# A change to a kernel

A Trainium2 kernel in raw Bass. Each change is traced through the code before it is run; then its result is given, and at the end why.

## The inputs

From the reference program:

~~~python
D_MODEL = 1024
BATCH = 1
SEQ = 512
DEPTH = 1
DEC_BATCH = 1
DEC_SEQ = 32
PAST_LEN = 128
CHUNK = 64
Q_BLOCK = 128
H_A = 8
DH_A = 64
WA = H_A * DH_A
H_B = 8
DK_B = 64
DV_B = 128
QK_B = H_B * DK_B
V_B = H_B * DV_B
CONV_W = 4
CONV_DIM = 2 * QK_B + V_B
N_GROUPS = 4
EXPERTS_PER_GROUP = 8
N_EXPERTS = N_GROUPS * EXPERTS_PER_GROUP
TOP_K = 2
D_EXPERT = 512
MOE_BLOCK = 128
EPS = 1e-6
IN_SPLITS = (WA, WA, WA, H_A, QK_B, QK_B, V_B, H_B, H_B, V_B, D_MODEL, D_MODEL)
D_IN = 3 * WA + H_A + 2 * QK_B + V_B + 2 * H_B + V_B + 2 * D_MODEL
kernel_name = "fox_gdn_hier_moe_streaming_step"
_drawn_inputs = setup_inputs
def setup_inputs(seed: int = 0) -> dict:
    key = jax.random.key(seed)
    ks = jax.random.split(key, 32)
    f32 = jnp.float32
    L = DEPTH
    def nrm(k, shape, scale):
        return jax.random.normal(k, shape, f32) * scale
    def gain(k, shape):
        return 1.0 + 0.05 * jax.random.normal(k, shape, f32)
    dt = jnp.exp(jax.random.uniform(ks[13], (L, H_B), f32, math.log(0.001), math.log(0.1)))
    return {
        "x_prompt": nrm(ks[0], (BATCH, SEQ, D_MODEL), 1.0),
        "x_sample": nrm(ks[1], (DEC_BATCH, DEC_SEQ, D_MODEL), 1.0),
        "cache_fox_k": nrm(ks[2], (L, DEC_BATCH, PAST_LEN, H_A, DH_A), 1.0),
        "cache_fox_v": nrm(ks[3], (L, DEC_BATCH, PAST_LEN, H_A, DH_A), 1.0),
        "cache_fox_logf": jax.nn.log_sigmoid(1.0 + jax.random.normal(ks[4], (L, DEC_BATCH, PAST_LEN, H_A), f32)),
        "state_gdn": nrm(ks[5], (L, DEC_BATCH, H_B, DK_B, DV_B), 0.1),
        "state_gdn_conv": nrm(ks[6], (L, DEC_BATCH, CONV_W - 1, CONV_DIM), 1.0),
        "g_mix": gain(ks[7], (L, D_MODEL)),
        "w_in": nrm(ks[8], (L, D_MODEL, D_IN), D_MODEL ** -0.5),
        "b_f": 1.0 + 0.1 * jax.random.normal(ks[9], (L, H_A), f32),
        "g_qnorm": gain(ks[10], (L, DH_A)),
        "g_knorm": gain(ks[11], (L, DH_A)),
        "w_conv": nrm(ks[12], (L, CONV_W, CONV_DIM), CONV_W ** -0.5),
        "a_log": jnp.log(jax.random.uniform(ks[14], (L, H_B), f32, 1.0, 16.0)),
        "dt_bias": dt + jnp.log(-jnp.expm1(-dt)),
        "g_onorm": gain(ks[15], (L, DV_B)),
        "b_gate": nrm(ks[16], (L, 2 * D_MODEL), 0.1),
        "w_br_a": nrm(ks[17], (L, WA, D_MODEL), WA ** -0.5),
        "w_br_b": nrm(ks[18], (L, V_B, D_MODEL), V_B ** -0.5),
        "w_out": nrm(ks[19], (L, D_MODEL, D_MODEL), D_MODEL ** -0.5),
        "g_ffn": gain(ks[20], (L, D_MODEL)),
        "w_grp": nrm(ks[21], (L, D_MODEL, N_GROUPS), D_MODEL ** -0.5),
        "b_grp": nrm(ks[22], (L, N_GROUPS), 0.01),
        "w_exp": nrm(ks[23], (L, D_MODEL, N_EXPERTS), D_MODEL ** -0.5),
        "b_exp": nrm(ks[24], (L, N_EXPERTS), 0.01),
        "w_e1": nrm(ks[25], (L, N_EXPERTS, D_MODEL, D_EXPERT), D_MODEL ** -0.5),
        "w_e3": nrm(ks[26], (L, N_EXPERTS, D_MODEL, D_EXPERT), D_MODEL ** -0.5),
        "w_e2": nrm(ks[27], (L, N_EXPERTS, D_EXPERT, D_MODEL), D_EXPERT ** -0.5),
    }
def setup_inputs(seed=0):
    import zlib
    import numpy as np
    out = dict(_drawn_inputs(seed))
    spreads = {}
    factors = {'b_grp': 2.777, 'b_exp': 4.275}
    for name, (base, spread) in spreads.items():
        noise = np.random.default_rng([zlib.crc32(name.encode()), seed]).standard_normal(out[name].shape)
        drawn = base * np.exp(spread * noise) if base else spread * noise
        out[name] = __import__('jax').numpy.asarray(drawn.astype(out[name].dtype))
    for name, factor in factors.items():
        out[name] = (out[name] * factor).astype(out[name].dtype)
    return out
~~~

## The kernel

This version passes the check below. Parts that the changes do not touch are left out, as marked.

~~~python
from contextlib import ExitStack
import concourse.bass as bass
from concourse import mybir
DT = mybir.dt
F32, F32R, I32, U32 = DT.float32, DT.float32r, DT.int32, DT.uint32
ALU = mybir.AluOpType
ACT = mybir.ActivationFunctionType
AX = mybir.AxisListType
D = 1024
KD = D // 128
NS, NP = 32, 512
NT = NS + NP
HALF = NT // 2
TILES = [(0, NS)] + [(NS + 128 * i, 128) for i in range(NP // 128)]
# ... lines 15 to 21 left out
NE, GROUPS, PER_GROUP, FE = 32, 4, 8, 512
# ... lines 23 to 26 left out
RING = 3
# ... lines 28 to 31 left out
NEG = -1e30
# ... lines 33 to 47 left out
class Marks:
    def __init__(self, sem, names):
        self.sem, self.at, self.made = sem, {n: i + 1 for i, n in enumerate(names)}, 0
    def mark(self, ins, name):
        self.made += 1
        assert self.at[name] == self.made, (name, self.at[name], self.made)
        return ins.then_inc(self.sem, 1)
    def wait(self, eng, name):
        eng.wait_ge(self.sem, self.at[name])
class Chain:
    def __init__(self, eng, sem, start=0):
        self.eng, self.sem, self.n = eng, sem, start
# ... lines 60 to 63 left out
class Kernel:
    def __init__(self, nc, ins, outs):
        self.nc, self.i, self.o = nc, ins, outs
        self.top = ExitStack()
        self.live, self.at, self.filled = [], {}, {}
    def sb(self, name, shape, dt=F32, ctx=None, high=False):
        size = 4
        for n in shape[1:]:
            size *= n
        size = -(-size // 32) * 32
        low, top = -(-self.nc.sbuf_base // 32) * 32, self.nc.sbuf_top // 32 * 32
        at = top - size if high else low
        for a, b in sorted(self.live, reverse=high):
            if (at >= b) if high else (at + size <= a):
                break
            at = min(at, a - size) if high else max(at, b)
        assert low <= at <= top - size, (name, size, sorted(self.live))
        span = (at, at + size)
        self.live.append(span)
        (ctx or self.top).callback(self.live.remove, span)
        self.at[name] = at
        return self.nc.alloc_sbuf_tensor_at(name, shape, dt, offset=at)
    def over(self, name, shape, dt, of, skip=0):
        return self.nc.alloc_sbuf_tensor_at(name, shape, dt, offset=self.at[of] + skip)
    def within(self, name, shape, dt, of, room):
# ... lines 89 to 93 left out
        assert self.filled[of] <= room, (name, self.filled[of])
        return self.over(name, shape, dt, of, skip)
    def sem(self, name, ctx=None):
        s = self.nc.alloc_semaphore(name=name)
        if ctx is None:
            self.stage_sems.append(s)
        return s
    def run(self, part):
        self.stage_sems = []
        with ExitStack() as self.stage:
            part(self)
        self.nc.clear_and_free_semaphores(self.stage_sems)
        self.nc.all_engine_barrier()
    def marks(self, name, names):
        return Marks(self.sem(name), list(names))
    def chain(self, eng, which):
        c = self.chains.get(which)
        if c is None:
            c = self.chains[which] = Chain(eng, self.sem("own_" + which, self.top))
        c.eng = eng
        return c
def build(nc, ins, outs):
    k = Kernel(nc, ins, outs)
    k.chains = {}
    with k.top:
        for which in ("vector", "scalar"):
            k.chain(None, which)
# ... lines 121 to 126 stand in the diff
        scratch = lambda name, *shape: nc.dram_tensor("g_" + name, list(shape), F32).ap()
        k.p_inverse, k.p_flipped = scratch("p_inverse", 128, 1024), scratch("p_flipped", 128, 1024)
        k.s_blocks, k.s_inverse = scratch("s_blocks", H, 1024), scratch("s_inverse", H, 1024)
        k.mt_rows, k.at_rows = scratch("mt_rows", 128, 4 * H, 128), scratch("at_rows", 128, 4 * H, 128)
        k.vz = scratch("values_gates", 12, 128, NT)
        tail = k.top.enter_context(ExitStack())
        rows = k.top.enter_context(ExitStack())
        with ExitStack() as mixer:
# ... lines 135 to 138 left out
            conv_ctx = mixer.enter_context(ExitStack())
            k.conv_ctx = conv_ctx
            k.fox_ctx, k.triu_ctx = mixer.enter_context(ExitStack()), mixer.enter_context(ExitStack())
            with ExitStack() as k.stream_ctx:
# ... lines 143 to 156 left out
                k.first_stream = Stream(k, "cv", chunks, k.stream_ctx, emptier, k.top,
                                        lambda c, h: k.bank[h if c > NCC else 2 * (c % 2) + h],
                                        lambda c: c - 1 if c > NCC else c - 2)
                with ExitStack() as k.start_ctx:
                    k.run(start)
                    k.run(convolved_projections)
                k.run(delta_net)
                conv_ctx.close()
                k.ybh = k.sb("yb_hi", [128, H, NT], F32R, k.yb_ctx)
                k.ybl = k.over("yb_lo", [128, H, NT], F32R, "conv_v")
                k.rows["yb"] = (k.ybh, k.ybl)
                attention(k)
                k.yb_ctx.close()
                k.sb("late", [128, 2 * KD * NT + 2 * KD * 512], F32, tail)
                k.mp = k.over("mix_prompt", [128, 4, 2, KD, 128], F32R, "late", 0)
# ... lines 172 to 178 stand in the diff
def start(k):
    nc, i = k.nc, k.i
    k.head_ones = k.sb("head_ones", [128, 128], F32, k.mixer)
    k.triu = k.sb("triu", [128, 512], F32, k.triu_ctx)
# ... lines 183 to 203 left out
    filled, ints, done, early = (k.sem("const_" + n) for n in ("filled", "ints", "done", "early"))
    k.small_in, k.hist_in = k.sem("small_in", k.top), k.sem("hist_in", k.top)
    x_loaded = [k.sem(f"x_loaded{t}") for t in range(5)]
    gain, zeroed = k.sem("nt_gain"), k.sem("nt_zeroed")
    rms = k.sem("nt_rms")
    normed = k.sem("nt_normed")
    moved = k.sem("nt_moved")
    hi_done = k.sem("nt_hi")
    lo_done = k.sem("nt_lo")
    with nc.Block() as block:
        @block.vector
        def _(v):
# ... lines 216 to 218 left out
            nc.vector.memset(k.striu[:], 1.0).then_inc(early, 1)
# ... lines 220 to 231 left out
            def normalise(t):
                c0, n = TILES[t]
                v.wait_ge(rms, t + 1)
                c(nc.vector.reciprocal(rr[0:n, t:t + 1], rt[0:n, t:t + 1]))
                if t >= 2:
                    v.wait_ge(moved, t - 1)
                nc.vector.scalar_tensor_tensor(out=xn[0:n, t % 2, :], in0=x[0:n, t, :], scalar=rr[0:n, t:t + 1],
                                               in1=g_mix[0:n, :], op0=ALU.mult, op1=ALU.mult).then_inc(normed, 1)
            v.wait_ge(gain, 16)
# ... lines 241 to 252 left out
        def _(g):
            g.wait_ge(early, 1)
# ... lines 255 to 258 left out
            g.memset(k.first_stream.raw[:, 0], 0.0).then_inc(zeroed, 1)
# ... lines 260 to 262 left out
            g.affine_select(out=k.later_neg[:], in_=k.later_neg[:], compare_op=ALU.is_ge, fill=NEG, base=0,
                            pattern=[[1, 128]], channel_multiplier=-1).then_inc(done, 1)
            g.affine_select(out=k.causal_neg[:], in_=k.causal_neg[:], compare_op=ALU.is_ge, fill=NEG, base=0,
# ... lines 266 to 278 left out
        def _(sp):
            for t, (c0, n) in enumerate(TILES):
                src = i["x_sample"][0] if t == 0 else i["x_prompt"][0, 128 * (t - 1):128 * t, :]
                sp.dma_start(x[0:n, t, :], src).then_inc(x_loaded[t], 16)
                if t == 0:
                    sp.dma_start(g_mix[:], i["g_mix"].broadcast_to([128, D])).then_inc(gain, 16)
            sp.wait_ge(zeroed, 1)
# ... lines 286 to 289 left out
            with nc.allow_non_contiguous_dma(reason="small parameters"):
# ... lines 291 to 303 left out
                for dst, src in loads:
                    sp.dma_start(dst, src).then_inc(k.small_in, 16)
                k.small_loads = 16 * len(loads)
        @block.scalar
        def _(a):
            c = k.chain(a, "scalar")
            a.wait_ge(early, 1)
            def squares(t):
# ... lines 312 to 314 left out
                nc.scalar.activation(rt[0:n, t:t + 1], stat[0:n, 0, t:t + 1], ACT.Sqrt, bias=k.eps[0:n, :],
                                     scale=1.0 / D).then_inc(rms, 1)
            def high(t):
                c0, n = TILES[t]
                a.wait_ge(moved, t + 1)
# ... lines 320 to 334 left out
        def _(pe):
            pe.wait_ge(ints, 1)
            for t, (c0, n) in enumerate(TILES):
# ... lines 338 to 343 left out
                last.then_inc(moved, 1)
# ... lines 345 to 357 left out
class Stream:
# ... lines 359 to 374 left out
        before = sum(1 for j in range(c) if self.emptier[j] == self.emptier[c])
        eng.wait_ge(self.emptied_of(c), 2 * before + h + 1)
    def load(self, sp, c):
# ... lines 378 to 380 left out
        for dst0, src in srcs:
            w = src.shape[-1]
            sp.dma_start(self.raw[:, c % RAWS, 0:nk, dst0:dst0 + w], src).then_inc(self.loaded[c % RAWS], 16)
    def loads_of(self, c):
        return 16 * sum(len(self.chunks[j][0]) for j in range(c % RAWS, c + 1, RAWS))
    def ahead(self, a, c, h):
# ... lines 387 to 403 left out
    def part(self, pe, c, h, d):
# ... lines 405 to 410 left out
        cols = slice(h * HALF, (h + 1) * HALF)
# ... lines 412 to 427 left out
        self.parts, at = {}, 0
# ... lines 429 to 439 left out
def convolved_projections(k):
# ... lines 441 to 445 left out
    with ExitStack() as ctx:
# ... lines 447 to 455 left out
        logged, rows, turned, copied = (k.sem("sm_" + n) for n in ("logged", "rows", "turned", "copied"))
# ... lines 457 to 468 left out
        with nc.Block() as block:
            @block.sync
            def _(sp):
# ... lines 472 to 479 left out
                sp.wait_ge(copied, 1)
# ... lines 481 to 492 left out
            def _(pe):
                for d in range(KD):
                    s.part(pe, 0, 1, d)
                for c in range(NCC):
                    s.product(pe, c + 1)
                    if c == 4:
# ... lines 499 to 502 left out
                        last.then_inc(turned, 1)
                    if c in group_at:
                        pe.wait_ge(copied, 1)
# ... lines 506 to 539 left out
            def _(v):
# ... lines 541 to 553 left out
                for c in range(NCC):
# ... lines 555 to 559 left out
                    if c == 5:
                        v.wait_ge(turned, 1)
                        c_(nc.vector.tensor_copy(k.smt[:, 1:5, :], k.bank[4][:, 0:384].rearrange("p (t m) -> p t m", t=4)))
                        nc.vector.tensor_copy(k.smt[0:NS, 0, :], k.bank[5][0:NS, 0:96]).then_inc(copied, 1)
# ... lines 564 to 581 left out
class Norms:
    def __init__(self, k, name, items, sq, rt, pairs):
        self.k, self.items, self.sq, self.rt, self.pairs = k, items, sq, rt, pairs
        self.nsq, self.nrt, self.npairs = sq.shape[1], rt.shape[1], len(pairs)
        self.squared, self.summed, self.logged, self.rooted, self.scaled = (
            k.sem(f"{name}_{n}") for n in ("squared", "summed", "logged", "rooted", "scaled"))
    def square(self, g, j):
# ... lines 589 to 592 left out
        self.k.nc.gpsimd.tensor_tensor(self.sq[:, j % self.nsq, :], T[:, c, :], T[:, c, :], ALU.mult).then_inc(self.squared, 1)
    def sums(self, pe, group):
        for j in group:
            pe.wait_ge(self.squared, j + 1)
# ... lines 597 to 634 left out
def delta_net(k):
# ... lines 636 to 652 left out
    with ExitStack() as ctx:
        sb = lambda name, shape, dt=F32: k.sb("g_" + name, shape, dt, ctx)
# ... lines 655 to 680 left out
        sem = lambda name: k.sem("g_" + name)
# ... lines 682 to 686 left out
        zeroed, unit, blocks_in, solved, flipped, back = (sem(n) for n in ("zeroed", "unit", "blocks_in", "solved", "flipped", "back"))
# ... lines 688 to 707 left out
        V, Ub, O, J = B[0:2], B[2], B[3:5], B[5]
        before, after = lambda t: S[:, (t + 1) % 2], lambda t: S[:, t % 2]
        cols = lambda t: slice(TILES[t][0], TILES[t][0] + TILES[t][1])
# ... lines 711 to 716 left out
        with nc.Block() as block:
            @block.sync
            def _(sp):
# ... lines 720 to 746 left out
                for r in range(1, 5):
                    for w, made, rows_out, gone in ((0, mt_m, k.mt_rows, mt_out), (1, at_m, k.at_rows, at_out)):
                        for a in A:
                            made.wait(sp, (r, a))
# ... lines 751 to 766 left out
                sp.wait_ge(zeroed, 2)
# ... lines 768 to 1028 left out
            def _(v):
# ... lines 1030 to 1053 left out
                for r in R:
                    w = width(r)
                    for a in A:
# ... lines 1057 to 1059 left out
                        for u in P4:
                            h, t, o = heads(r, a)[u], tiles(r)[u], slice(u * w, u * w + w)
                            dst = mts[:, h, :] if r == 0 else made_ring[:, 0, r % 2, a, u, :]
# ... lines 1063 to 1065 left out
                    for a in A:
# ... lines 1067 to 1069 left out
                        dst = ats[:, a::2, :] if r == 0 else made_ring[:, 1, r % 2, a]
# ... lines 1071 to 1086 left out
                def next_state(t):
# ... lines 1088 to 1090 left out
                    dst = after(t).rearrange("p u n -> p (u n)")
# ... lines 1092 to 1132 left out
            def _(s):
                act = nc.scalar.activation
                def keep(name):
                    for c, h in fill.halves(name):
# ... lines 1137 to 1140 left out
                        dst = k.fT[:, c - c0_, f] if i < 0 else stage[:, i % 2, f]
                        act(dst, s_.bank(c, h)[:, 0:HALF], ACT.Copy if i < 4 else ACT.Silu).then_inc(s_.emptied_of(c), 1)
# ... lines 1143 to 1237 left out
            def _(g):
# ... lines 1239 to 1250 left out
                gp.memset(Xs[:], 0.0).then_inc(zeroed, 1)
                gp.memset(Xt[:], 0.0).then_inc(zeroed, 1)
# ... lines 1253 to 1333 left out
def head_rows(k):
    nc, ctx = k.nc, k.stage
    s_, fT, vt, kTs = k.first_stream, k.fT, k.vt, k.kTs
    sb = lambda name, shape: k.sb("f1_" + name, shape, F32, ctx)
# ... lines 1338 to 1351 left out
    SK = PAST + NS
    with nc.Block() as block:
        @block.sync
        def _(sp):
# ... lines 1356 to 1361 left out
            for t, (c0, n) in enumerate(TILES):
                for what, src, sem, gone in (("k", kt[0:n, t % 2, :], kc, k_out[t % 2]), ("v", vt[0:n, t, :], vc, v_out)):
                    sp.wait_ge(sem, t + 1)
                    dst = k.o[what + ("_s" if t == 0 else "_p")][0, 0].rearrange("t h c -> t (h c)")
                    dst = dst if t == 0 else dst[128 * (t - 1):128 * t, :]
                    sp.dma_start(dst, src).then_inc(gone, 16)
# ... lines 1368 to 1380 left out
        def _(pe):
# ... lines 1382 to 1384 left out
            def turn(t, bank, src, turned, copied):
                c0, n = TILES[t]
                if t >= 2:
                    pe.wait_ge(copied, t - 1)
                for c in range(4):
                    last = nc.tensor.transpose(bank[t % 2][0:n, 128 * c:128 * c + 128], src[:, c, c0:c0 + n], k.ident[:])
                last.then_inc(turned, 1)
# ... lines 1392 to 1506 left out
def fox_heads(k):
# ... lines 1508 to 1512 left out
    SK = PAST + NS
# ... lines 1514 to 1520 left out
    sb = lambda name, shape, dt=F32: k.sb("f_" + name, shape, dt, ctx)
# ... lines 1522 to 1524 left out
    masked, bias, biasc, score, biased, probs, scaled, turned, turnedc, out, outh, outl = (
        k.sem("f_" + n) for n in ("masked", "bias", "biasc", "score", "biased", "probs", "scaled", "turned", "turnedc",
# ... lines 1527 to 1530 left out
    with nc.Block() as block:
        @block.gpsimd
        def _(g):
            def mask(j):
# ... lines 1535 to 1537 left out
                if 0 < t < 4:
                    g.wait_ge(biased, j)
# ... lines 1540 to 1556 left out
        def _(pe):
# ... lines 1558 to 1568 left out
            def scores(j):
# ... lines 1570 to 1572 left out
                if j >= 1:
                    pe.wait_ge(biased, j)
# ... lines 1575 to 1579 left out
            def turn(j):
# ... lines 1581 to 1588 left out
                last.then_inc(turned, 1)
# ... lines 1590 to 1616 left out
        def _(v):
# ... lines 1618 to 1628 left out
            def biases(j):
# ... lines 1630 to 1633 left out
                if j >= 2:
                    v.wait_ge(turned, j - 1)
                cols = slice(0, nk) if t == 0 else slice(SK, SK + nk)
                for a in A:
                    last = nc.vector.tensor_tensor_reduce(out=pr[0:n, j % 2, a, 0:nk], in0=S[a][0:n, 0:nk],
                                                          in1=ncb[0:n, p % 2, a, cols], scale=1.0, scalar=-3e38,
                                                          op0=ALU.add, op1=ALU.max, accum_out=st[0:n, 0, 2 * j + a:2 * j + a + 1])
                own(last)
                nc.vector.tensor_scalar(st[0:n, 1, 2 * j:2 * j + 2], st[0:n, 0, 2 * j:2 * j + 2], -1.0, None, ALU.mult)\
                    .then_inc(biased, 1)
# ... lines 1644 to 1668 left out
        def _(a):
            def keep(name):
                for c, h in fill.halves(name):
# ... lines 1672 to 1676 left out
                    s_.ahead(a, c, h)
            def spread(p, i):
                x, f = sides[i]
                a.wait_ge(bias, 4 * p + i + 1)
                if p >= 2 and i == 0:
                    a.wait_ge(biased, 5 * (p - 1))
                nc.scalar.activation(ncb[:, p % 2, x, f], Z[:, 0:f.stop - f.start], ACT.Copy).then_inc(biasc, 1)
            def exps(j):
                p, t = items[j]
                n, nk, blocks = sizes(t)
                a.wait_ge(biased, j + 1)
# ... lines 1688 to 1692 left out
            def copy(j):
                p, t = items[j]
                n, nk, blocks = sizes(t)
                a.wait_ge(turned, j + 1)
# ... lines 1697 to 1723 left out
def mixed_rows(k):
# ... lines 1725 to 1730 left out
    with nc.Block() as block:
        @block.sync
        def _(sp):
            for j in range(4):
# ... lines 1735 to 1744 stand in the diff
                        s_.split_lo(g, GA0 + 2 * c + x + LEAD)
                o.split_lo(g, c)
                if c >= 2:
                    o.split_lo(g, KD + c - 2)
# ... lines 1749 to 1758 left out
        def _(a):
            for c in range(KD):
# ... lines 1761 to 1763 left out
                for h in range(2):
                    keep_gate(k, a, g, h, ga[:, c % 2, :], c)
                    s_.ahead(a, g, h)
                o.split_hi(a, c)
                for h in range(2):
                    a.wait_ge(s_.half, 2 * (g + 1) + h + 1)
                    s_.ahead(a, g + 1, h)
# ... lines 1771 to 1795 left out
class OutStream:
    def __init__(self, k, ctx):
        self.k = k
        self.raw = k.over("o_raw", [128, KD, 512], F32, "late", 2 * 4 * KD * NT)
        self.wlo = k.over("o_lo", [128, KD, 512], F32R, "late", 2 * 4 * KD * NT)
        self.whi = k.over("o_hi", [128, KD, 512], F32R, "late", 2 * 4 * KD * NT + 4 * KD * 512)
# ... lines 1802 to 1807 left out
    def load(self, sp, j):
        if j >= KD:
            sp.wait_ge(self.used, j - KD + 1)
        src = self.k.i["w_out"][0, 128 * (j % KD):128 * (j % KD) + 128, 512 * (j // KD):512 * (j // KD) + 512]
        sp.dma_start(self.raw[:, j % KD, :], src).then_inc(self.loaded[j % KD], 16)
# ... lines 1813 to 1833 left out
        for d in chunks:
            if first:
                pe.wait_ge(self.lo, self.turn[KD + d] + 1)
            last = self.products(pe, bank, t, d, d == 0)
        return last
# ... lines 1839 to 1844 stand in the diff
    k.w1, k.w3, k.w2 = [], [], []
    k.w1_loaded, k.w3_loaded, k.w2_loaded = ([sem(f"{w}_loaded{s}") for s in range(n)]
                                             for w, n in (("w1", RING + 1), ("w3", RING + 1), ("w2", RING)))
    for s in range(2):
        k.w1.append(k.sb(f"e_w1_{s}", [128, KD, FE], F32, k.rings))
        k.w3.append(k.sb(f"e_w3_{s}", [128, KD, FE], F32, k.rings))
        k.w2.append(k.sb(f"e_w2_{s}", [128, FE // 128, D], F32, k.rings))
    s, size = 2, 4 * KD * FE
    k.w1.append(k.over(f"e_w1_{s}", [128, KD, FE], F32, "late", 0))
    k.w3.append(k.over(f"e_w3_{s}", [128, KD, FE], F32, "late", size))
    k.w2.append(k.over(f"e_w2_{s}", [128, FE // 128, D], F32, "late", 2 * size))
    k.w1.append(k.over("e_w1_3", [128, KD, FE], F32, "late", 3 * size))
# ... lines 1857 to 1863 stand in the diff
    k.nmore = k.sb("more_blocks", [1, 1], I32, ctx)
    k.wt = k.sb("token_weight", [128, 5, 2], F32, ctx)
    keep = lambda name, *dims: k.sb("c_" + name, [128] + list(dims), F32, ctx)
    k.lg, k.gm, k.em8, k.rank = keep("logits", 5, NL), keep("gmax", 5, 8), keep("emax", 5, 8), keep("rank", 2, 5)
    k.oh, k.iota, k.token, k.total = keep("oh", 2, 5, NE), keep("iota", NE), keep("token", 5), keep("total", NE)
    k.slots, k.half = keep("slots", 2 * SLOTS), keep("half", 2)
    k.last_tabled, k.cleared = sem("last_tabled"), sem("b_cleared")
    k.gain = k.sb("g_ffn_runs", [128, KD], F32, ctx)
    k.xn, k.xg = keep("xn", D), k.sb("b_rows", [128, RING, D // 2], F32, ctx)
    k.first_oh = k.over("c_first_oh", [128, 5, SLOTS], F32, "b_rows")
    k.sb("b_work", [128, D], F32, ctx)
    k.xT = k.over("b_xT", [128, KD, SLOTS], F32, "b_work")
    k.hm = k.over("b_hidden", [128, FE // 2], F32, "b_work", 4 * KD * SLOTS)
    k.hT = k.over("b_hiddenT", [128, 2, 128], F32, "b_work", 4 * KD * SLOTS + 2 * FE)
    k.xn_s = [k.over("c_xn_sample0", [128, D // 2], F32, "late", 16 * KD * FE),
# ... lines 1879 to 1893 stand in the diff
    return src[0, e] if isinstance(e, int) else src[0, bass.ds(e, 1)].rearrange("o r n -> (o r) n")
def load_weights(k, sp, name, tiles, loaded, e, slot):
    src = expert_matrix(k, name, e).rearrange("(p k) n -> p (k n)", p=128)
    sp.dma_start(tiles[slot][:].rearrange("p k n -> p (k n)"), src).then_inc(loaded[slot], 16)
def load_up(k, sp, e, slot):
    load_weights(k, sp, "w_e1", k.w1, k.w1_loaded, e, slot)
    load_weights(k, sp, "w_e3", k.w3, k.w3_loaded, e, slot)
def load_half(k, sp, name, tile, part, e, loaded):
    src = expert_matrix(k, name, e).rearrange("(p k) n -> p (k n)", p=128)
    half = slice(2048 * part, 2048 * part + 2048)
    sp.dma_start(tile[:].rearrange("p k n -> p (k n)")[:, half], src[:, half]).then_inc(loaded, 16)
def load_down_half(k, sp, e, slot, part, loaded):
    src = expert_matrix(k, "w_e2", e).rearrange("(a p b) n -> p a (b n)", a=2, p=128)
    sp.dma_start(k.w2[slot][:].rearrange("p (a b) n -> p a (b n)", a=2)[:, part], src[:, part]).then_inc(loaded, 16)
def load_down(k, sp, e, slot):
    src = expert_matrix(k, "w_e2", e).rearrange("(a p b) n -> p a (b n)", a=2, p=128)
    sp.dma_start(k.w2[slot][:].rearrange("p (a b) n -> p a (b n)", a=2), src).then_inc(k.w2_loaded[slot], 16)
def project_and_choose(k):
    nc, o = k.nc, k.out_stream
    V, T = nc.vector, k.early
    xn, xn_s, junk, xT = [k.xn, T("xn_odd", D)], k.xn_s, k.xn_s[1], [T(f"xT{m}", 4, 128) for m in range(3)]
    s0, s1, rt, rr = T("sum0", 5), T("sum1", 5), T("root", 5), T("rms", 5)
    iN, sN, token_i = T("iota_i", NE, dt=I32), T("slot_i", 2 * SLOTS, dt=I32), T("token_i", 5, dt=I32)
# ... lines 1917 to 1925 stand in the diff
    k.tabled = tabled = [k.sem(f"c_tabled{j}") for j in range(2)]
    placed = k.sem("c_placed")
    P, TA, TB, L, C, S = k.bank[0:2], k.bank[2], k.bank[3], k.bank[4:6], k.bank[6], k.bank[7]
    slot = lambda i: i % 2 if i < 4 else 2
    tiles = [(i, t, TILES[t][0], TILES[t][1]) for i, t in enumerate(ORDER)]
# ... lines 1931 to 1940 stand in the diff
        sp.wait_ge(projected, 2)
        load_weights(k, sp, "w_e1", k.w1, k.w1_loaded, 2, 2)
        sp.wait_ge(projected, 4)
        load_weights(k, sp, "w_e3", k.w3, k.w3_loaded, 2, 2)
        sp.wait_ge(projected, 5)
        load_down(k, sp, 2, 2)
        load_weights(k, sp, "w_e1", k.w1, k.w1_loaded, 3, 3)
        sp.wait_ge(k.normed, 5)
        sp.wait_ge(k.picked, 1)
# ... lines 1950 to 1957 stand in the diff
        g.iota(token_i[:], pattern=[[256, 5]], base=-256 - 2 * NT, channel_multiplier=2).then_inc(made, 1)
        g.wait_ge(made, 3)
        g.iota(token_i[:, 0:1], pattern=[[0, 1]], base=2 * NP - 2 * NT, channel_multiplier=2).then_inc(made, 1)
        for j in (2 * KD - 2, 2 * KD - 1):
# ... lines 1962 to 1967 left out
    def on_scalar(a):
        def move(i, n, h, bank):
            m = 2 * i + h
            a.wait_ge(turned, m + 1)
            if m >= 3:
                a.wait_ge(scored, m - 2)
            nc.scalar.activation(xT[m % 3][:, :, 0:n], bank[:, 0:4 * n].rearrange("p (k n) -> p k n", k=4), ACT.Copy)\
                .then_inc(moved, 1)
# ... lines 1976 to 1978 left out
        a.wait_ge(zeroed, 1)
        for i, t, c0, n in tiles:
            a.wait_ge(added0, i + 1)
            nc.scalar.activation(junk[0:n, :], k.x[0:n, t, 0:512], ACT.Square, accum_out=s0[0:n, t:t + 1]).then_inc(squared, 1)
            a.wait_ge(squared, i + 1)
        move(0, tiles[0][3], 0, TA)
        for s in range(1, RING):
            nc.scalar.activation(k.xg[:, s, :], k.striu[:, 0:1].broadcast_to([128, D // 2]), ACT.Copy).then_inc(k.cleared, 1)
        a.wait_ge(based, 1)
        for i, t, c0, n in tiles:
            if i >= 1:
                move(i, n, 0, TA)
            a.wait_ge(added1, i + 1)
            c(nc.scalar.activation(junk[0:n, :], k.x[0:n, t, 512:], ACT.Square, accum_out=s1[0:n, t:t + 1]))
            nc.scalar.activation(rt[0:n, t:t + 1], s1[0:n, t:t + 1], ACT.Sqrt, bias=s0[0:n, t:t + 1],
                                 scale=1.0 / D).then_inc(rms, 1)
# ... lines 1995 to 2010 left out
    def on_tensor(pe):
        def turn(i, t, n, h, bank):
            if h == 0:
                pe.wait_ge(added0, 5 if i == 0 else i + 1)
            else:
                pe.wait_ge(added1, i + 1)
            if i >= 1:
                pe.wait_ge(moved, 2 * i + h - 1)
# ... lines 2019 to 2021 left out
            last.then_inc(turned, 1)
        def score(i, n, h):
            pe.wait_ge(moved, 2 * i + h + 1)
            if h == 0:
                pe.wait_ge(weighed, 1)
                if i >= 2:
                    pe.wait_ge(biased, i - 1)
            for d in range(4):
                last = nc.tensor.matmul(L[i % 2][0:n, 0:NL], xT[(2 * i + h) % 3][:, d, 0:n], k.wr[:, 4 * h + d, :],
                                        start=(h == 0 and d == 0), stop=(h == 1 and d == 3))
            last.then_inc(scored, 1)
        def count(i, n):
            pe.wait_ge(chosen, i + 1)
            if i >= 1:
                pe.wait_ge(ranked, i)
                nc.tensor.matmul(C[0:n, 0:NE], k.ones[:, 0:n], run[:, i % 2, :], start=True, stop=False)
            nc.tensor.matmul(C[0:n, 0:NE], k.striu[0:n, 0:n], both[0:n, slot(i), :], start=(i == 0), stop=True).then_inc(counted, 1)
        def place(i, n):
            pe.wait_ge(ranked, i + 1)
            for j in range(2):
                at = 2 * NE * (i == 4) + NE * j
                last = nc.tensor.matmul(S[:, at:at + NE], r1[j][0:n, :], b1[0:n, j, :],
# ... lines 2044 to 2053 left out
        def project(i, chunks):
            if i >= 2:
                pe.wait_ge(added1, i - 1)
# ... lines 2057 to 2077 left out
        pe.wait_ge(chosen, 6)
        nc.tensor.matmul(L[1][:, 0:NE], k.ones[:], run[:, 1, :], start=True, stop=True).then_inc(counted, 1)
# ... lines 2080 to 2082 left out
    def on_vector(v):
        c = k.chain(v, "vector")
        V.memset(s0[:], 0.0).then_inc(zeroed, 1)
# ... lines 2086 to 2094 left out
        c(V.memset(run[:], 0.0))
        v.wait_ge(o.x_loaded, 32)
        for i, t, c0, n in tiles:
            V.tensor_tensor(k.x[0:n, t, 0:512], k.x[0:n, t, 0:512], k.bank[2 + t][0:n, :], ALU.add).then_inc(added0, 1)
        v.wait_ge(made, 4)
        V.tensor_copy(k.iota[:], iN[:])
# ... lines 2101 to 2107 stand in the diff
            t, n = tiles[i][1], tiles[i][3]
            if i >= 1:
                v.wait_ge(listed, i)
            for j in range(2):
                V.tensor_scalar(b1[0:n, j, :], k.oh[0:n, j, t, :], k.token[0:n, t:t + 1], None, ALU.mult)
# ... lines 2113 to 2125 left out
        for i, t, c0, n in tiles:
            rows = slice(0, n)
            v.wait_ge(projected, i + 1)
            V.tensor_tensor(k.x[rows, t, 512:], k.x[rows, t, 512:], P[i % 2][rows, :], ALU.add).then_inc(added1, 1)
            if i >= 1:
                ranks(i - 1)
            v.wait_ge(rms, i + 1)
            V.reciprocal(rr[rows, t:t + 1], rt[rows, t:t + 1]).then_inc(inverted, 1)
            v.wait_ge(inverted, i + 1)
            v.wait_ge(scored, 2 * i + 2)
            V.scalar_tensor_tensor(out=k.lg[rows, t, :], in0=L[i % 2][rows, 0:NL], scalar=rr[rows, t:t + 1],
                                   in1=k.br[rows, :], op0=ALU.mult, op1=ALU.add).then_inc(biased, 1)
            v.wait_ge(biased, i + 1)
# ... lines 2139 to 2141 left out
            c(V.tensor_scalar(pen[rows, :], k.iota[rows, 0:GROUPS], gf[rows, :], NEG, ALU.not_equal, ALU.mult))
            c(V.tensor_tensor(em[rows, :].rearrange("p (g e) -> p g e", g=GROUPS),
                              k.lg[rows, t, 8:].rearrange("p (g e) -> p g e", g=GROUPS),
                              pen[rows, :].unsqueeze(2).broadcast_to([n, GROUPS, PER_GROUP]), ALU.add))
# ... lines 2146 to 2151 left out
            V.tensor_tensor(both[rows, slot(i), :], k.oh[rows, 0, t, :], k.oh[rows, 1, t, :], ALU.add).then_inc(chosen, 1)
            v.wait_ge(chosen, i + 1)
            op = V.tensor_tensor(run[:, (i + 1) % 2, :], run[:, i % 2, :], both[:, slot(i), :], ALU.add)
            if i < 4:
                c(op)
            else:
                op.then_inc(chosen, 1)
# ... lines 2159 to 2169 left out
        V.scalar_tensor_tensor(out=k.idx[:, 0:NE], in0=sums[:, 0:NE], scalar=k.half[:, 0:1], in1=sums[:, NE:2 * NE],
                               op0=ALU.add, op1=ALU.add).then_inc(k.picked, 1)
    return on_sync, on_gpsimd, on_scalar, on_tensor, on_vector
def expert_blocks(k):
    nc = k.nc
    V = nc.vector
    FH, NF = FE // 2, FE // 128
    further = -(-NT // SLOTS)
    ctx = k.stage
    at = k.sb("b_index", [128, RING], I32, ctx)
    to = k.sb("b_target", [128, 1], I32, ctx)
# ... lines 2181 to 2183 left out
    y = k.over("b_y", [128, D // 2], F32, "late", 16 * KD * FE)
    T = lambda name, *dims: k.sb("m_" + name, [128] + list(dims), F32, ctx)
    which, second, target = T("sums", 2 * NE), T("second", NE), T("target", NE)
    gd, e2, gs, wa = T("gdiff", 5, GROUPS), T("e2", 5), T("gsum", 5), T("wa", 5)
    full, ov, oi, ob = T("full", further - 1), T("over", NE), T("cum", 2, NE), T("before", NE)
    obr, q, s_ = T("obr", 10), T("q", 10), T("s", 10)
    cmpq = k.over("m_cmpq", [128, 10, further - 1], F32, "c_xn")
    past = 4 * 5 * 2 * SLOTS
    cmpt = k.over("m_cmpt", [128, NE, further - 1], F32, "c_xn", past)
    tmp = k.over("m_tmp", [128, 10, NE], F32, "c_xn", past)
    blk, more, tv = T("blk", 10), T("more", 10), T("tokens", 2, 5)
    r1 = k.over("m_rank_oh", [128, 5, 2 * SLOTS], F32, "c_xn")
    last_oh = k.over("m_last_oh", [128, 5, 2 * SLOTS], F32, "c_xn")
    last_rows = k.over("m_last_rows", [128, 5, 128], F32, "e_w1_1")
    weigh = k.over("m_weigh", [128, 5, 128], F32, "c_xn")
    nothing = k.over("b_nothing", [128, D // 2], F32, "c_xn", 2 * D)
    ohw = T("last_weight", 2, 5)
    other = k.over("m_other", [128, 2 * SLOTS], F32, "c_xn", past)
    b1 = k.over("m_blk_oh", [128, 10, MORE], F32, "c_xn", past)
    cmpj, ejf = k.over("m_cmpj", [128, MORE, NE], F32, "c_xn"), T("ejf", MORE)
    names = ("index", "first", "up", "silu", "hidden", "hturned", "hcopied", "down", "out")
    turned, copied = k.turned, k.copied
# ... lines 2206 to 2208 left out
    blank, blanked, weighed, last_made, last_turned, last_kept, last_in, finished = (k.sem("m_" + n) for n in (
        "blank", "blanked", "weighed", "last_made", "last_turned", "last_kept", "last_in", "finished"))
# ... lines 2211 to 2218 left out
    def fetch(g, b, half, n, prev):
        wait(g, turned, prev + 1)
        nc.gpsimd.tensor_copy(at[:, half:half + 1], k.idx[:, bass.ds(b, 1)]).then_inc(index, 1)
        g.wait_ge(index, b + 1 - RING)
        nc.gpsimd.tensor_tensor(spare[:, 0:1], k.one[0:SLOTS, :], k.one[0:SLOTS, :], ALU.add)
        g.indirect_dma_start(out=xg[:, half, :], out_offset=None, in_=k.halves,
                             in_offset=bass.IndirectOffsetOnAxis(ap=at[:, half:half + 1], axis=0),
                             bounds_check=2 * NT - 1, oob_is_err=False).then_inc(gathered[half], 16)
        g.wait_ge(gathered[half], 16 * n + 16)
    def scatter(g, b, column):
        g.wait_ge(out, b + 1)
        nc.gpsimd.tensor_copy(to[:], k.dst[:, bass.ds(column, 1)]).then_inc(aimed, 1)
# ... lines 2231 to 2234 left out
    def turn(pe, b, half, n):
        pe.wait_ge(gathered[half], 16 * n + 16)
        pe.wait_ge(copied, 2 * b)
# ... lines 2238 to 2252 left out
    def products(pe, b, u, nu, d2, nd, half, m, own=False, ahead=None, halves=False):
        if own:
            turn(pe, b, half, m).then_inc(turned, 1)
        pe.wait_ge(copied, 2 * b + 1)
        wait(pe, hidden, b)
        for bank, w, loaded, made in ((1, k.w1, k.w1_loaded, first), (2, k.w3, k.w3_loaded, up)):
# ... lines 2259 to 2261 left out
            for d in range(KD):
                if bank == 1 and d == 4:
                    pe.wait_ge(copied, 2 * b + 2)
# ... lines 2265 to 2271 left out
            last.then_inc(made, 1)
        if ahead is not None:
            turn(pe, b + 1, *ahead).then_inc(turned, 1)
# ... lines 2275 to 2295 left out
    def columns(v, b, a):
        if a == 0:
            v.wait_ge(turned, b + 1)
            wait(v, up, b)
        f = slice(4 * a, 4 * a + 4)
        nc.vector.tensor_tensor(xT[:, f], X[a][:, 0:4 * SLOTS].rearrange("p (k s) -> p k s", k=4),
                                k.gain[:, f].unsqueeze(2).broadcast_to([128, 4, SLOTS]), ALU.mult).then_inc(copied, 1)
# ... lines 2303 to 2358 left out
    def on_sync(sp):
# ... lines 2360 to 2396 left out
        for m, t in enumerate(ORDER):
            c0, rows = TILES[t]
            sp.wait_ge(finished, 2 * m + 2)
            dst = k.o["y_s"][0] if t == 0 else k.o["y_p"][0, 128 * (t - 1):128 * t, :]
            sp.dma_start(dst, k.x[0:rows, t, :]).then_inc(summed, 16)
# ... lines 2402 to 2438 left out
    def on_tensor(pe):
# ... lines 2440 to 2455 left out
        turn_first().then_inc(turned, 1)
# ... lines 2457 to 2459 left out
        pe.wait_ge(weighed, 1)
# ... lines 2461 to 2479 left out
    def on_scalar(a):
# ... lines 2481 to 2484 left out
        def beside(b):
            if b == NE - 2:
# ... lines 2487 to 2492 left out
                last.then_inc(weighed, 1)
        run_blocks(a, scalar_part, beside)
    def on_vector(v):
# ... lines 2496 to 2579 left out
        aim(which, NE, k.dst[:, 0:NE]).then_inc(targets, 1)
# ... lines 2581 to 2656 left out
~~~

## The check

Each version is built for the chip and then run in the instruction-level simulator with its race detector on. The run must end, and the outputs must be finite and agree with the reference within bounds. A version can fail by a data race, a semaphore race, a deadlock, NaN or inf, wrong values, a read of memory that it has not written, or a refusal by the build. The simulator fills memory that was never written with NaN and refuses most reads of bytes that still belong to an earlier tile.

## Change 1, to the kernel above

~~~diff
--- before.py
+++ after.py
@@ -121,6 +121,7 @@
         k.gathered = [k.sem(f"b_gathered{s}", k.top) for s in range(RING)]
         k.got = [k.sem(f"y_got{m}", k.top) for m in range(10)]
         k.late = k.sem("late_stores", k.top)
+        k.router_padded, k.router_loaded = k.sem("router_padded", k.top), k.sem("router_loaded", k.top)
         k.bank = [k.top.enter_context(nc.psum_tensor(f"bank{b}", [128, 512], F32)) for b in range(8)]
         k.table = nc.dram_tensor("token_rows", [NT, D], F32).ap()
         k.ytok = nc.dram_tensor("choice_rows", [4 * NT, D // 2], F32).ap()
@@ -172,7 +173,9 @@
                 k.ms = k.over("mix_sample", [128, 2, KD, NS], F32R, "late", 4 * 2 * KD * NP)
                 k.out_stream = OutStream(k, tail)
                 k.x = k.sb("x_rows", [128, 5, D], F32, rows)
-                k.run(mixed_rows)
+                with ExitStack() as router:
+                    k.router_rows = k.sb("router_rows", [128, ROUTER], F32, router)
+                    k.run(mixed_rows)
         with ExitStack() as k.experts, ExitStack() as k.rings:
             expert_tensors(k)
             k.run(choices_and_experts)
@@ -1735,10 +1738,15 @@
                 o.load(sp, j)
             sp.dma_start(k.x[0:NS, 0, :], k.i["x_sample"][0]).then_inc(o.x_loaded, 16)
             sp.dma_start(k.x[:, 1:5, :], k.i["x_prompt"][0].rearrange("(t p) n -> p t n", p=128)).then_inc(o.x_loaded, 16)
+            sp.wait_ge(k.router_padded, 2)
+            load_router(k, sp)
             for j in range(4, 2 * KD - 2):
                 o.load(sp, j)
         @block.gpsimd
         def _(g):
+            wr, br, cols, runs = router_parts(k)
+            g.memset(wr, 0.0).then_inc(k.router_padded, 1)
+            g.memset(br, NEG).then_inc(k.router_padded, 1)
             for c in range(KD):
                 for x in range(2):
                     if GA0 + 2 * c + x + LEAD < len(s_.chunks):
@@ -1839,6 +1847,7 @@
 ORDER = [1, 2, 3, 4, 0]
 ROW0 = [NP] + [128 * t for t in range(4)]
 NL = 8 + NE
+ROUTER = KD * NL + NL + 2 * KD
 def expert_tensors(k):
     nc, ctx = k.nc, k.experts
     sem = lambda name: k.sem(name, ctx)
@@ -1857,7 +1866,7 @@
     k.w3.append(k.sb("e_w3_3", [128, KD, FE], F32, k.rings, high=True))
     k.halves = k.table.rearrange("t (two n) -> (t two) n", two=2)
     k.rest, k.begun, k.front = [sem(f"rest{i}") for i in range(3)], sem("b_begun"), [sem(f"front{i}") for i in range(2)]
-    k.router_loaded, k.turned, k.copied = (sem(n) for n in ("router_loaded", "b_turned", "b_copied"))
+    k.turned, k.copied = sem("b_turned"), sem("b_copied")
     k.idx = k.sb("slot_token", [128, NB], I32, ctx)
     k.dst = k.sb("slot_target", [128, NB], I32, ctx)
     k.eid = k.sb("more_expert", [1, MORE], I32, ctx)
@@ -1879,15 +1888,23 @@
               k.over("c_xn_sample1", [128, D // 2], F32, "b_work", 4 * KD * SLOTS)]
     k.joined = sem("b_joined")
     k.early = lambda name, *dims, dt=F32: k.within("c_" + name, [128] + list(dims), dt, "e_w3_3", size)
-    k.wr, k.br, k.gcol = k.early("w_router", KD, NL), k.early("b_router", NL), k.early("g_ffn_cols", KD)
+    k.wr, k.br = k.early("w_router", KD, NL), k.early("b_router", NL)
+    ahead = k.at["router_rows"] - k.at["e_w2_0"]
+    assert 0 <= ahead <= 4 * (KD * FE - ROUTER)
+    k.router_rows = k.over("c_router_rows", [128, ROUTER], F32, "e_w2_0", ahead)
+def router_parts(k):
+    at = (0, KD * NL, KD * NL + NL, KD * NL + NL + KD, ROUTER)
+    wr, br, cols, runs = (k.router_rows[:, a:b] for a, b in zip(at[:-1], at[1:]))
+    return wr.rearrange("p (k n) -> p k n", k=KD), br, cols, runs
 def load_router(k, sp):
+    wr, br, cols, runs = router_parts(k)
     with k.nc.allow_non_contiguous_dma(reason="router columns"):
-        for dst, src in ((k.wr[:, :, 0:GROUPS], k.i["w_grp"][0].rearrange("(k p) n -> p k n", p=128)),
-                         (k.wr[:, :, 8:], k.i["w_exp"][0].rearrange("(k p) n -> p k n", p=128)),
-                         (k.gcol[:], k.i["g_ffn"][0].rearrange("(k p) -> p k", p=128)),
-                         (k.br[:, 0:GROUPS], k.i["b_grp"].broadcast_to([128, GROUPS])),
-                         (k.br[:, 8:], k.i["b_exp"].broadcast_to([128, NE])),
-                         (k.gain[:], k.i["g_ffn"][0].rearrange("(p k) -> p k", k=KD))):
+        for dst, src in ((wr[:, :, 0:GROUPS], k.i["w_grp"][0].rearrange("(k p) n -> p k n", p=128)),
+                         (wr[:, :, 8:], k.i["w_exp"][0].rearrange("(k p) n -> p k n", p=128)),
+                         (cols, k.i["g_ffn"][0].rearrange("(k p) -> p k", p=128)),
+                         (br[:, 0:GROUPS], k.i["b_grp"].broadcast_to([128, GROUPS])),
+                         (br[:, 8:], k.i["b_exp"].broadcast_to([128, NE])),
+                         (runs, k.i["g_ffn"][0].rearrange("(p k) -> p k", k=KD))):
             sp.dma_start(dst, src).then_inc(k.router_loaded, 16)
 def expert_matrix(k, name, e):
     src = k.i[name]
@@ -1917,9 +1934,9 @@
     gi, gf, pen, em, ei, ef = T("gidx", 8, dt=U32), T("gsel", 1), T("penalty", GROUPS), T("em", NE), T("eidx", 8, dt=U32), T("esel", 2)
     both, run, tmp = T("both", 3, NE), T("run", 2, NE), T("tmp", NE)
     r1, b1 = [T(f"rank_oh{j}", 2 * SLOTS) for j in range(2)], T("blk_oh", 2, NE)
-    made, padded, zeroed, based, weighed, added0, added1, squared, rms, turned, moved, scored, biased, chosen, \
+    made, zeroed, based, weighed, added0, added1, squared, rms, turned, moved, scored, biased, chosen, \
         counted, ranked, listed, projected, columns, inverted, k.picked, k.normed = (k.sem("c_" + n) for n in (
-            "made", "padded", "zeroed", "based", "weighed", "added0", "added1", "squared", "rms", "turned", "moved",
+            "made", "zeroed", "based", "weighed", "added0", "added1", "squared", "rms", "turned", "moved",
             "scored", "biased", "chosen", "counted", "ranked", "listed", "projected", "columns", "inverted", "picked", "normed"))
     sums = both[:, 0:2, :].rearrange("p a e -> p (a e)")
     other, scaled = T("first_other", SLOTS), T("first_scaled", 1)
@@ -1931,10 +1948,8 @@
     def on_sync(sp):
         for j in (2 * KD - 2, 2 * KD - 1):
             o.load(sp, j)
-        load_weights(k, sp, "w_e1", k.w1, k.w1_loaded, 0, 0)
-        sp.wait_ge(padded, 2)
-        load_router(k, sp)
-        load_weights(k, sp, "w_e3", k.w3, k.w3_loaded, 0, 0)
+        load_up(k, sp, 0, 0)
+        sp.wait_ge(weighed, 1)
         load_down(k, sp, 0, 0)
         load_up(k, sp, 1, 1)
         load_down(k, sp, 1, 1)
@@ -1950,8 +1965,6 @@
         sp.wait_ge(tabled[1], 32)
         load_weights(k, sp, "w_e3", k.w3, k.w3_loaded, 3, 3)
     def on_gpsimd(g):
-        g.memset(k.wr[:], 0.0).then_inc(padded, 1)
-        g.memset(k.br[:], NEG).then_inc(padded, 1)
         g.iota(iN[:], pattern=[[1, NE]], base=0, channel_multiplier=0).then_inc(made, 1)
         g.iota(sN[:].rearrange("p (a g r) -> p a g r", a=2, r=SPREAD), pattern=[[0, 2], [1, SLOTS // SPREAD], [SLOTS // SPREAD, SPREAD]],
                base=0, channel_multiplier=0).then_inc(made, 1)
@@ -2101,7 +2114,10 @@
         V.tensor_copy(k.slots[:], sN[:])
         c(V.tensor_copy(k.token[:], token_i[:]))
         v.wait_ge(k.router_loaded, 16 * 6)
-        V.tensor_tensor(k.wr[:], k.wr[:], k.gcol[:].unsqueeze(2).broadcast_to([128, KD, NL]), ALU.mult).then_inc(weighed, 1)
+        wr, br, cols, runs = router_parts(k)
+        V.tensor_copy(k.br[:], br)
+        c(V.tensor_copy(k.gain[:], runs))
+        V.tensor_tensor(k.wr[:], wr, cols.unsqueeze(2).broadcast_to([128, KD, NL]), ALU.mult).then_inc(weighed, 1)
         v.wait_ge(squared, 5)
         V.tensor_scalar(s0[:], s0[:], 1.0 / D, EPS, ALU.mult, ALU.add).then_inc(based, 1)
         def ranks(i):
~~~

### Trace

**1. The hunks.**
- `build`: adds `router_padded` and `router_loaded` in `k.top`.
- Around `mixed_rows`: `router_rows` `[128, ROUTER]` is allocated and freed after the stage.
- `mixed_rows`, SP: waits `router_padded >= 2`, then runs `load_router`. GpSimd: two memsets.
- `ROUTER = KD*NL + NL + 2*KD`.
- `expert_tensors`: drops the stage-local `router_loaded` and `k.gcol`, asserts an offset, and aliases `c_router_rows` into `e_w2_0`.
- `router_parts` and `load_router`: new destinations.
- `project_and_choose`: `padded` is gone; SP runs `load_up(0,0)`, then waits `weighed >= 1`, then `load_down(0,0)`.
- `on_gpsimd`: loses its memsets of `k.wr` and `k.br`.
- `on_vector`: copies `br` and `runs`, then multiplies from staged `wr`.

**2. Sizes.** `NL = 8 + 32 = 40`. `ROUTER = 320 + 40 + 16 = 376` floats, or 1504 bytes. The cuts are 0, 320, 360, 368, 376, giving `wr` 320, `br` 40, `cols` 8 and `runs` 8. `wr` rearranges to `[128, 8, 40]`. The DMA parts are `0:4` and `8:40` of each row, then `br[0:4]` and `br[8:40]`, and both 8-wide gains. Columns 4 to 7 are written only by the memsets: 0.0 in `wr`, NEG in `br`. These are the padding values that `k.wr` and `k.br` had before. Every byte is written.

**3. Memset against DMA.** Could a load land before its memset? GpSimd issues `g.memset(wr, 0.0).then_inc(k.router_padded, 1)` and the same for `br`. Only these two increment it, and SP waits for 2, so both have completed. The memsets come first in GpSimd's shown body, ahead of any wait on a load that SP issues later, so no cycle arises. The operands are fp32 in SBUF, legal for GpSimd. SP's later `o.load(4..13)` calls are merely delayed.

**4. Crossing the stage boundary.** Six loads of 16 reach `router_loaded = 96`, maybe after the stage has ended. Does `run` clear it? `sem(name, ctx)` appends to `stage_sems` only when `ctx is None`. Both semaphores pass `k.top`, so the clear skips them. The reader waits `v.wait_ge(k.router_loaded, 16 * 6)` = 96, the full sum. The Trainium skill's DMA page says that only the full count shows that data landed; with all six loads counted and the full total awaited, no partial count can satisfy it.

**5. Do the bytes stay untouched after `router` closes?** The span is removed from `live`, so a new tensor can claim it. `e_w2_0` is `[128, 4, 1024]`, 16384 bytes. The assertion demands `0 <= ahead <= 4*(4096-376) = 14880`, and 14880 + 1504 = 16384, so the whole block lies inside `e_w2_0`. That span is live in `k.rings`, so later `sb` calls avoid it; `e_w1_0`, `e_w3_0` and the slot 1 tensors are disjoint. `c_router_rows` has the same absolute address, since `over` adds `ahead` to `at["e_w2_0"]`.

**6. Can that assertion fail?** `sb` is first-fit from the bottom. The 1504-byte block would take the lowest hole left by mixer tensors, while `e_w1_0` and `e_w3_0` take 32 KiB first. A small hole low down would give a negative `ahead`. Which contexts are closed by then, and what else is live, stands in left-out lines. The sum cannot be formed. This stays a risk of a build refusal, with no printed line establishing it.

**7. Old users of the staged bytes at the memset.** Might a store of an earlier stage still read them? `late_stores` is a semaphore for stores that outlive a stage, and its users are left out. The barrier in `run` orders engine work; by itself it does not wait for such an outstanding store. Nothing printed places such a store under `router_rows`; undetermined.

**8. Overwrite of the staged rows.** The first writer of `e_w2_0` is `load_down(k, sp, 0, 0)`, now after `sp.wait_ge(weighed, 1)`. `load_up(0,0)` before it writes slots of `w1` and `w3` only. Vector order is: `tensor_copy(k.br, br)`, `c(tensor_copy(k.gain, runs))`, then the multiply carrying `weighed`. All three reads precede the increment. The chained wait covers the second; the first precedes it in VectorE's queue, which the Trainium skill's PSUM page calls strict FIFO. So the overwrite is ordered after the reads.

**9. Deadlock through the new SP wait.** What does `weighed` need? `x_loaded >= 32` was issued in `mixed_rows`; `made >= 4` comes from four GpSimd iotas at the head of its body; `router_loaded` is at 96 from the earlier stage. The five `added0` additions read `k.bank[2 + t]`; any output weight block they still lack is at most `j = 14, 15`, both issued by SP before the wait. GpSimd's `for j in (2*KD-2, 2*KD-1)` also depends on those two only. No requirement points to `load_down(0,0)` or anything after it. The later `projected >= 2` waits remain behind it in order, and projection shows no need of expert weights.

**10. New destinations.** `k.wr` is now written once by the multiply, and PE waits `weighed >= 1` before its first `score`. `k.br` is first read by `scalar_tensor_tensor` on VectorE, after the copy and the chain. `k.gain` is read in `columns` on VectorE, much later. Is `wr * cols` the same product? `cols` uses `(k p) -> p k`, matching `wr`'s `(k p)` rows, as `gcol` did. `runs` keeps `(p k)`. The broadcast `[128, 8, 40]` matches. Values are unchanged.

**11. Removed names.** `padded` leaves both the tuple and the string list, at the same place, so the names stay aligned. Its wait and both its increments go too. `k.gcol` disappears from every printed reader. The region filled through `early` shrinks, so its room check eases.

**12. Space and semaphores.** The mixed stage grows by 1504 bytes, and two semaphores live from the beginning, one net new in the last stage. Both growths are small; the totals cannot be formed.

**13. Weighing.** The ordering is closed at each hand-over: padding to load, load to multiply, multiply to overwrite. The riskiest new access is the expert 0 down weight landing on the staged router rows, closed by `sp.wait_ge(weighed, 1)`. What remains open is placement: the assertion on `ahead` and a possible late store beneath the block. The forecast is a pass, with a refused build as the leading alternative.

Verdict before the run: it passes the check (chance of passing: 80 in 100).

### Result

The version read memory that it had not written, or went out of bounds.

~~~text
RuntimeError: Attempt to read data for sbuf tensor c_router_rows_8438 (id: 147) accessed memory that's potentially conflicting with
  - router_rows_7228 (line 85, 
~~~

## Trying a fix

The message refuses a read through `c_router_rows_8438` (id 147): its bytes still belong to `router_rows_7228`, whose line 85 is the allocation that ends `sb`. The rest is cut. In `mixed_rows` both memsets and all six loads write through `router_rows`. Then `expert_tensors` rebinds `k.router_rows` to `k.over("c_router_rows", ...)`, so `router_parts` in `on_vector` hands `tensor_copy(k.br, br)` and the two reads after it a tensor through which nothing was written. That added line set the fault off; step 5 checked only the equal address. The repair must make the reader use the tensor that was written. Dropping the rebinding does so for all three reads. No other printed hand-over of the change has this slip.

~~~diff
--- before.py
+++ after.py
@@ -1892,5 +1892,4 @@
     ahead = k.at["router_rows"] - k.at["e_w2_0"]
     assert 0 <= ahead <= 4 * (KD * FE - ROUTER)
-    k.router_rows = k.over("c_router_rows", [128, ROUTER], F32, "e_w2_0", ahead)
 def router_parts(k):
     at = (0, KD * NL, KD * NL + NL, KD * NL + NL + KD, ROUTER)
~~~

Writer and reader now share `router_rows`, which still owns the bytes because `load_down(k, sp, 0, 0)` first writes there after `weighed`. Closing `router` only removes the span from `live`; the tensor object stays usable. The kept assertion, which the build already passed, holds the block inside `e_w2_0`. Space and semaphore counts do not grow. What remains is a later fault that the refusal hid, such as a race on the down weight's overwrite; that seems unlikely. Chance of passing: 88 in 100.

The patched version passed the check.

The pass confirms that the staged rows are legally read through `router_rows`, and that no fault hidden behind the refused read remains for the simulator; the patched version was not run on a chip. Addresses, instructions and waits are the same as before, so the patch changes only which tensor the reads name and quiets the check. It adds no order and gives up neither an overlap nor a part of the change.

## Why change 1 failed

The rule, from the check's description: most reads of bytes that still belong to an earlier tile are refused. The failing run shows that an equal address does not lift this. Before the change, memsets, loads and reads all used one set of tensors made in `expert_tensors`: `k.wr`, `k.br`, `k.gcol` and `k.gain`.

By the code the chip would read the same loaded bytes, with `router_loaded` at 96 before the reads and `weighed` before `load_down(k, sp, 0, 0)`.

The trace in hindsight. Step 5 went wrong. It closes on "`c_router_rows` has the same absolute address", without asking under which name the bytes were written. The printed code answers: `load_router` and the memsets run in `mixed_rows`, before `expert_tensors` rebinds the name; no write under the new name follows, and `on_vector` reads through it.

Step 6's worry, a refused `assert 0 <= ahead`, did not come about: the failing run reached a read, so the assertion held. Step 7's possible late store raised no fault in the patched version's run.

Step 12's "one net new in the last stage" is wrong: `router_loaded` and `padded` were both live there before, and `router_loaded` and `router_padded` are now, so that stage gains none. Step 1's "stage-local" is wrong too: the old `router_loaded` was made with `k.experts` as its `ctx`, so it was not in `stage_sems` either. Step 13 ranked the overwrite as the riskiest access, where the read under a new name was. Steps 4, 8 and 9 hold.

To carry over. When a change re-declares the same bytes under a new tensor, check that the bytes read through it were written through it first, or keep reading them through the tensor that was written; an equal address and sound semaphores do not satisfy this simulator.
